# A change to a kernel

A Trainium2 kernel in raw Bass. Each change is traced through the code before it is run; then its result is given, and at the end why.

## The inputs

From the reference program:

~~~python
D_MODEL = 1024
BATCH = 1
SEQ = 512
DEPTH = 1
MEM_LEN = 256
HEAD_DIM = 64
ATTN_WIDTH = D_MODEL // 2
N_Q_HEADS = ATTN_WIDTH // HEAD_DIM
N_KV_HEADS = N_Q_HEADS // 4
Q_PER_KV = N_Q_HEADS // N_KV_HEADS
WINDOW = 128
BLOCK = 128
CONV_CH = D_MODEL // 4
CONV_WIDTH = 31
MEM_WIDTH = D_MODEL // 4
N_MEM_HEADS = MEM_WIDTH // HEAD_DIM
MIX_WIDTH = ATTN_WIDTH + CONV_CH + MEM_WIDTH
ROPE_THETA = 500000.0
ROPE_DIM = HEAD_DIM // 4
D_FF = 256 * math.ceil(8 * D_MODEL / 3 / 256)
EPS = 1e-6
Q_COLS = N_Q_HEADS * HEAD_DIM
KV_COLS = N_KV_HEADS * HEAD_DIM
GLU_COLS = 2 * CONV_CH
MQ_COLS = N_MEM_HEADS * HEAD_DIM
IN_COLS = Q_COLS + 2 * KV_COLS + GLU_COLS + MQ_COLS
SPLITS = [Q_COLS, Q_COLS + KV_COLS, Q_COLS + 2 * KV_COLS, Q_COLS + 2 * KV_COLS + GLU_COLS]
DEPTH_2 = 2
N_MIXERS = 2
N_HEADS = 16
N_KV_HEADS_2 = 4
GROUP = N_HEADS // N_KV_HEADS_2
IDX_HEADS = 8
IDX_DIM = 64
TOPK_MAX = 256
Q_BLOCK = 128
ROPE_THETA_2 = 10000.0
CONV_WIDTH_2 = 3
NORM_EPS = 1e-6
def setup_inputs(seed=0):
    out = dict(first_inputs(seed))
    for name, value in second_inputs(seed + 1).items():
        if name != "x":
            out[name + "_2"] = value
    return out
def setup_inputs(seed=0):
    import zlib
    import numpy as np
    out = dict(_drawn_inputs(seed))
    spreads = {}
    factors = {'g_q': 7.972,
     'g_k': 7.877,
     'sinks': 64.0,
     'b_dw': 3.859,
     'g_conv_ln': 2.918,
     'b_conv_ln': 8.0,
     'g_mem': 8.0,
     'g_mq': 8.0,
     'g_mk': 8.0,
     'norm1_g_2': 4.602,
     'norm2_g_2': 7.299,
     'attn_q_norm_g_2': 8.0,
     'attn_k_norm_g_2': 8.0,
     'idx_k_ln_g_2': 8.0,
     'idx_k_ln_b_2': 8.0}
    for name, (base, spread) in spreads.items():
        noise = np.random.default_rng([zlib.crc32(name.encode()), seed]).standard_normal(out[name].shape)
        drawn = base * np.exp(spread * noise) if base else spread * noise
        out[name] = __import__('jax').numpy.asarray(drawn.astype(out[name].dtype))
    for name, factor in factors.items():
        out[name] = (out[name] * factor).astype(out[name].dtype)
    return out
~~~

## The kernel

This version passes the check below. Parts that the changes do not touch are left out, as marked.

~~~python
from contextlib import ExitStack
import math
import numpy as np
import concourse.bass as bass
from concourse import mybir
ALU = mybir.AluOpType
ACT = mybir.ActivationFunctionType
F32 = mybir.dt.float32
F32R = mybir.dt.float32r
I32 = mybir.dt.int32
AX_X = mybir.AxisListType.X
P = 128
T = 512
D = 1024
KC = D // P
FF = 2816
FC = FF // P
M = 256
TT = T // P
# ... lines 20 to 26 stand in the diff
DOWN_JOBS = 4 * KC
ADA = 512
ADA_STEPS = 2 * 6 * D // ADA
ADA_PER_FFN = 8
CONV_A = 31
# ... lines 32 to 40 left out
NO_SINK = -3e38
# ... lines 42 to 59 left out
class Marks:
    def __init__(self, sem, keys):
        self.sem, self.keys, self.given = sem, list(keys), 0
        self.value = {k: n + 1 for n, k in enumerate(self.keys)}
        assert len(self.value) == len(self.keys)
    def at(self, key):
        assert self.keys[self.given] == key, (key, self.keys[self.given])
        self.given += 1
        return self.sem
def build(nc, A, out):
    ctx = ExitStack()
    with ctx:
        def sem(name):
            return ctx.enter_context(nc.semaphore(name))
        def keep(name, cols, dt=F32):
            return ctx.enter_context(nc.sbuf_tensor(name, [P, cols], dt))
        x = keep("x", KC * T)
        h_hi = keep("h_hi", KC * T, F32R)
        h_lo = keep("h_lo", KC * T, F32R)
# ... lines 79 to 85 left out
        ones = keep("ones", P)
# ... lines 87 to 90 left out
        flat = keep("flat", 3 * KC)
        tiny = keep("tiny", 2)
# ... lines 93 to 98 stand in the diff
            with ExitStack() as s:
                return [s.enter_context(nc.sbuf_tensor(n, [P, c], dt)) for n, c, dt in wanted]
        hid_hi, hid_lo = stage_memory([("hid_hi", FC * T, F32R), ("hid_lo", FC * T, F32R)])
        (matsA, memx, mh_hi, mh_lo, qA, kA, vA, mq, mk, mv, cosA, sinA, glu, conv, sig, smA, pA, pTA, qnA, hsA, hrA,
         ropA, zeroA) = stage_memory([
# ... lines 104 to 122 stand in the diff
            return t[:, k * width:(k + 1) * width]
        def col(name, n=0, count=1):
            at = COLS[name][0] + n
            return cols[:, at:at + count]
        def f32(ap):
            return ap.bitcast(F32)
# ... lines 129 to 135 stand in the diff
        for stage, count in (("ffn0", UP_JOBS + DOWN_JOBS), ("mixA", len(TILES_A)), ("outA", KC),
                             ("ffn1", UP_JOBS + DOWN_JOBS), ("mixB", len(TILES_B)), ("outB", KC),
# ... lines 138 to 140 left out
            at += count
        JOBS = at
# ... lines 143 to 149 stand in the diff
        w_lo_done = sem("w_lo_done")
        job_done = sem("job_done")
# ... lines 152 to 176 left out
        def has_norm(t):
            return t[:2] in ("kA", "qA", "mq", "mk", "kB", "qB", "ki")
        def has_rope(t):
# ... lines 180 to 187 stand in the diff
            for t in tiles:
# ... lines 189 to 204 stand in the diff
        u_negmax = Marks(sem("u_negmax"), UNITS)
        u_exp = Marks(sem("u_exp"), UNITS)
        u_inv = Marks(sem("u_inv"), UNITS)
        u_prob = Marks(sem("u_prob"), UNITS)
        u_turned = Marks(sem("u_turned"), UNITS)
# ... lines 210 to 217 stand in the diff
        i_sum = Marks(sem("i_sum"), IDX)
        TOPS = []
        for b in range(1, TT):
# ... lines 221 to 237 stand in the diff
            if n >= 0:
                eng.wait_ge(marks.sem, n + 1)
        block = ctx.enter_context(nc.Block())
        @block.sync
        def _(sp):
# ... lines 243 to 258 left out
            def project(stage, count):
                J = first_job[stage]
                with sp.Fori(0, count // 4) as i:
                    for s in range(4):
# ... lines 263 to 269 stand in the diff
            ffn(1)
            J = first_job["mixB"]
            for t, name in enumerate(TILES_B):
                width = KC * 8 if name == "wi" else WT
# ... lines 274 to 305 left out
        def _(pe):
# ... lines 307 to 363 left out
            def project(stage, r, ready_sem, ready, hi=h_hi, lo=h_lo):
                J = first_job[stage]
                with pe.Fori(0, KC // 4) as i:
                    for s in range(4):
# ... lines 368 to 371 left out
                        product(None, bank(s), [(weights(J + s, k), (chunk(hi, k), chunk(lo, k))) for k in range(KC)],
                                True, True)\
                            .then_inc(job_done, 1)
            def freed(tiles, m):
# ... lines 376 to 378 left out
                if is_token_major(t) or t == "ki" or t[0] == "g":
# ... lines 380 to 385 stand in the diff
                t, js = tiles[m], first_job[stage] + m
# ... lines 387 to 389 left out
                dest = bank(m % 4)
# ... lines 391 to 401 left out
                elif is_token_major(t):
                    width = 8 if t == "wi" else P
                    for q in range(TT):
                        mm = product(ready if q == 0 else None, dest[:, q * width:(q + 1) * width],
                                     [(moving(k, q * P, P), weights(js, k, width)) for k in range(KC)], True, True)
                else:
                    mm = product(ready, dest, [(weights(js, k), moving(k)) for k in range(KC)], True, True)
                mm.then_inc(job_done, 1)
# ... lines 410 to 445 stand in the diff
                U = UNITS.index(unit)
                after(pe, u_pt, unit)
                G = GROUPS.index((kind, j))
                if b == 0 and half == 0 and G >= 2:
                    after(pe, g_lo, GROUPS[G - 2])
                dest = bank(4 + G % 2)[half * HD:(half + 1) * HD, b * P:(b + 1) * P]
# ... lines 452 to 459 left out
            for m in range(len(TILES_A) + 2):
# ... lines 461 to 464 left out
                if m >= 2 and has_rope(TILES_A[m - 2]):
                    head_turn(TILES_A[m - 2], matsA, "pair_a", qnA)
                if m == 4:
# ... lines 468 to 481 stand in the diff
                if kind == "win":
# ... lines 483 to 488 left out
            def valuesA(unit):
                kind, j, b, half = unit
# ... lines 491 to 493 left out
                else:
                    vs = [mv[:, (j * MT + q) * P + half * HD:(j * MT + q) * P + (half + 1) * HD] for q in range(MT)]
# ... lines 496 to 501 stand in the diff
            ffn(1)
# ... lines 503 to 560 left out
        def _(act):
# ... lines 562 to 619 left out
            def tables(which, rop, sin, cos):
# ... lines 621 to 624 left out
                act.activation(cos[:, :], rop[:, T:2 * T], ACT.Sin, bias=tiny[:, 1:2], scale=-1.0)\
                    .then_inc(a_misc.at((which, "cos")), 1)
            def head_square(t, js, hs, src=None):
                n = h_sq.value[t] - 1
# ... lines 629 to 651 stand in the diff
                U = UNITS.index(unit)
                after(act, u_turned, unit)
                after_nth(act, u_out, U - 2)
                act.activation(pT[:, (U % 2) * width:(U % 2) * width + n], bank(2 + U % 2)[:, 0:n], ACT.Copy)\
                    .then_inc(u_pt.at(unit), 1)
            def group_high(kind, j, dest):
                G = GROUPS.index((kind, j))
# ... lines 659 to 678 stand in the diff
                act.activation(chunk(w_hi, j, WT), chunk(w_raw, j, WT), ACT.Copy).then_inc(w_hi_done, 1)
# ... lines 680 to 684 left out
            act.activation(qA[:, :], memx[:, :], ACT.Square).then_inc(a_misc.at("mem_sq"), 1)
            J = first_job["mixA"]
            for m in range(len(TILES_A) + 2):
                if m < len(TILES_A):
                    t = TILES_A[m]
# ... lines 690 to 696 stand in the diff
                        act.activation(dest, bank(m % 4)[:, 0:W], ACT.Copy).then_inc(evac.at(t), 1)
                    elif t[0] == "g":
                        act.wait_ge(job_done, J + m + 1 + RING)
# ... lines 700 to 707 stand in the diff
                        .then_inc(a_misc.at("mem_std"), 1)
# ... lines 709 to 728 stand in the diff
            project("outA", 2)
# ... lines 730 to 734 left out
            for m in range(len(TILES_B) + 2):
                if m < len(TILES_B):
# ... lines 737 to 741 left out
                    elif t == "wi":
                        act.wait_ge(job_done, J + m + 1 + RING)
                        act.activation(wi[:, :], bank(m % 4)[:, 0:TT * 8], ACT.Copy, scale=WI_SCALE)\
                            .then_inc(evac.at(t), 1)
                    elif t[:2] == "vB":
                        act.wait_ge(job_done, J + m + 1 + RING)
                        act.activation(chunk(vB, int(t[2])), bank(m % 4), ACT.Copy).then_inc(evac.at(t), 1)
                    elif has_norm(t):
                        head_square(t, J + m, hsB)
                if m == 1:
                    after(act, d_misc, "ki_ctr")
# ... lines 753 to 760 stand in the diff
                    for h in range(8):
                        I = IDX.index((b, h))
                        after(act, i_score, (b, h))
# ... lines 764 to 769 stand in the diff
            norm(5, modc[:, 6 * KC:7 * KC])
# ... lines 771 to 785 left out
        def _(dve):
# ... lines 787 to 898 left out
                dve.tensor_copy(two, one.bitcast(I32)).then_inc(did("pos"), 1)
# ... lines 900 to 910 left out
            def head_norm(t, js, gain, hr, dest, src=None, bias=None):
                W = M if t[:2] == "mk" else T
                after(dve, h_std, t)
                dve.reciprocal(hr[:, 0:W], hr[:, 0:W]).then_inc(h_rstd.at(t), 1)
                after(dve, h_rstd, t)
                if has_rope(t):
                    after_nth(dve, h_sin, h_rot.value[t] - 3)
                if bias is None:
                    dve.scalar_tensor_tensor(dest, bank(js % 4)[:, 0:W], gain, hr[:, 0:W], ALU.mult, ALU.mult)\
                        .then_inc(h_normed.at(t), 1)
                else:
                    dve.scalar_tensor_tensor(dest, src, gain, hr[:, 0:W], ALU.mult, ALU.mult)\
                        .then_inc(d_misc.at("ki_g"), 1)
                    after(dve, d_misc, "ki_g")
# ... lines 925 to 947 stand in the diff
                    dve.tensor_scalar(small[:, 4 + s:5 + s], small[:, s:s + 1], sink, -SCALE, ALU.max, ALU.mult)\
                        .then_inc(u_negmax.at(unit), 1)
                else:
                    dve.tensor_scalar(small[:, 4 + s:5 + s], small[:, s:s + 1], -SCALE, None, ALU.mult)\
# ... lines 952 to 958 stand in the diff
                dve.tensor_scalar(p[:, at:at + n], p[:, at:at + n], small[:, 12 + s:13 + s], None, ALU.mult)\
                    .then_inc(u_prob.at(unit), 1)
            def group_low(kind, j, dest):
                G = GROUPS.index((kind, j))
                after(dve, g_hi, (kind, j))
# ... lines 964 to 976 stand in the diff
            dve.memset(tiny[:, 1:2], math.pi / 2).then_inc(hid_done, 2)
# ... lines 978 to 999 left out
            dve.memset(glu[:, PAD_A + T:2 * PAD_A + T], 0.0)
# ... lines 1001 to 1018 stand in the diff
                    lead(J + m)
                    if t[0] == "a":
                        c = int(t[1])
                        after(dve, evac, f"g{c}")
# ... lines 1023 to 1032 stand in the diff
                    head_rope(t, qnA, ropA, sinA, cosA, kA[:, :] if t == "kA" else chunk(qA, int(t[2])))
                if m == 1:
                    after(dve, a_misc, "mem_sq")
                    dve.tensor_reduce(ssum[:, 0:M], qA[:, :].rearrange("p (k t) -> p t k", k=KC), AX_X, ALU.add)\
                        .then_inc(d_misc.at("mem_sum"), 1)
                if m == 6:
# ... lines 1039 to 1041 left out
                    for k in range(KC):
                        dve.scalar_tensor_tensor(chunk(memx, k, M), chunk(memx, k, M), col("g_mem", k), ssum[:, M:2 * M],
                                                 ALU.mult, ALU.mult).then_inc(d_misc.at(("mem", k)), 1)
                if m == 8:
# ... lines 1046 to 1078 stand in the diff
                      lambda kind, j: j if kind == "win" else 6 + j)
            project("outA", 2, whole)
# ... lines 1081 to 1123 left out
            for m in range(len(TILES_B) + 2):
                if m < len(TILES_B):
                    lead(J + m)
                if m == 1:
                    after(dve, p_misc, "ki_total")
                    dve.scalar_tensor_tensor(kraw[:, :], bank(6), -1.0 / HD, kraw[:, :], ALU.mult, ALU.add)\
                        .then_inc(d_misc.at("ki_ctr"), 1)
                if m == 2:
# ... lines 1132 to 1143 stand in the diff
                    t = TILES_B[m - 2]
                    whole_of = {"kB": kB, "qB": qB, "qi": qi}[t[:2]]
# ... lines 1146 to 1154 left out
                    take_top(3, range((m - 14) * 4, (m - 13) * 4))
            def maskB(unit):
# ... lines 1157 to 1168 stand in the diff
            gains(2, "n1_1", 7, 24)
# ... lines 1170 to 1213 left out
        for which, width, theta, n in ((2, 16, 500000.0, 0), (3, HD, 10000.0, 1)):
# ... lines 1215 to 1234 left out
def layout(v):
    a = {}
    mats, freq = matrices()
# ... lines 1238 to 1263 left out
    q, k, vv, u, mq = np.split(w, [512, 640, 768, 1280], axis=1)
# ... lines 1265 to 1271 stand in the diff
    w = g["attn_w_in_2"][0]
    q, k, vv, qi, ki, wi = np.split(w, [1024, 1280, 1536, 2048, 2112], axis=1)
# ... lines 1274 to 1297 left out
~~~

## The check

Each version is built for the chip and then run in the instruction-level simulator with its race detector on. The run must end, and the outputs must be finite and agree with the reference within bounds. A version can fail by a data race, a semaphore race, a deadlock, NaN or inf, wrong values, a read of memory that it has not written, or a refusal by the build. The simulator fills memory that was never written with NaN and refuses most reads of bytes that still belong to an earlier tile.

## Change 1, to the kernel above

~~~diff
--- before.py
+++ after.py
@@ -20,7 +20,7 @@
 MT = M // P
 HD = 64
 RING = 4
-LEAD = 2
+LEAD = 3
 WT = KC * P
 DOWN_CUTS = (0, 6, 12, 17, 22)
 UP_JOBS = 2 * FC
@@ -93,6 +93,8 @@
         sink8 = keep("sink8", 8)
         small = keep("small", 4 * 4)
         top8 = keep("top8", 8)
+        qstd = keep("qstd", 8 * 8)
+        qinv = keep("qinv", 8 * 8)
         wi = keep("wi", TT * 8)
         ps = ctx.enter_context(nc.psum_tensor("ps", [P, 8 * T], F32))
         def stage_memory(wanted):
@@ -104,19 +106,20 @@
             ("matsA", NMATS, F32), ("memx", KC * M, F32), ("mh_hi", KC * M, F32R), ("mh_lo", KC * M, F32R),
             ("qA", 4 * T, F32), ("kA", T, F32), ("vA", TT * P, F32), ("mq", 2 * T, F32), ("mk", 2 * M, F32),
             ("mv", 2 * MT * P, F32), ("cosA", T, F32), ("sinA", T, F32), ("glu", 2 * (PAD_A + T), F32),
-            ("conv", 2 * T, F32), ("sig", T, F32), ("smA", 2 * (M + 8), F32), ("pA", 3 * (M + 8), F32),
+            ("conv", 2 * T, F32), ("sig", T, F32), ("smA", 2 * (M + 8), F32), ("pA", 4 * (M + 8), F32),
             ("pTA", 2 * M, F32), ("qnA", 2 * T, F32), ("hsA", 2 * T, F32), ("hrA", T, F32), ("ropA", 2 * T, F32),
             ("zeroA", M, F32)])
         (matsB, qB, kB, vB, qi, ki, cosB, sinB, dmask, score, relu, smB, pB, pTB, qnB, hsB, hrB, ropB, kraw) = \
             stage_memory([
                 ("matsB", NMATS, F32), ("qB", 8 * T, F32), ("kB", 2 * T, F32), ("vB", TT * 2 * P, F32),
                 ("qi", 4 * T, F32), ("ki", T, F32), ("cosB", T, F32), ("sinB", T, F32), ("dmask", 9 * P, F32),
-                ("score", 9 * P, F32), ("relu", 2 * T, F32), ("smB", 2 * T, F32), ("pB", 3 * T, F32),
+                ("score", 9 * P, F32), ("relu", 2 * T, F32), ("smB", 2 * T, F32), ("pB", 4 * T, F32),
                 ("pTB", 2 * T, F32), ("qnB", 2 * T, F32), ("hsB", 2 * T, F32), ("hrB", T, F32), ("ropB", 2 * T, F32),
                 ("kraw", T, F32)])
         zc, c_sb, tap, y_hi, y_lo = stage_memory([
             ("zc", 2 * (PAD_B + T), F32), ("c_sb", 2 * T, F32), ("tap", 2 * T, F32), ("y_hi", KC * T, F32R),
             ("y_lo", KC * T, F32R)])
+        SCORE_BANKS = (0, 1, 6)
         def bank(n):
             return ps[:, n * T:(n + 1) * T]
         def chunk(t, k, width=T):
@@ -129,7 +132,7 @@
         UNITS_A = [("win", j, b, half) for j in range(4) for b in range(TT) for half in range(2)]
         UNITS_A += [("mem", j, b, half) for j in range(2) for b in range(TT) for half in range(2)]
         UNITS_B = [("dsa", j, b, half) for j in range(8) for b in range(TT) for half in range(2)]
-        TILES_A = ["vA", "kA", "qA0", "qA1", "qA2", "qA3", "g0", "a0", "g1", "a1", "mq0", "mq1",
+        TILES_A = ["g0", "a0", "g1", "a1", "vA", "kA", "qA0", "qA1", "qA2", "qA3", "mq0", "mq1",
                    "mk0", "mk1", "mv0", "mv1"]
         TILES_B = ["ki", "wi", "qi0", "qi1", "qi2", "qi3", "vB0", "vB1", "kB0", "kB1"] + [f"qB{t}" for t in range(8)]
         first_job, at = {}, 0
@@ -143,7 +146,7 @@
         WEIGHTS = {"outA": "w_out", "outB": "w_out_b", "outC": "w_out_c", "mixA": "w_mix", "mixB": "w_mix_b",
                    "mixC": "w_mix_c"}
         consts_in = sem("consts_in")
-        x_in = sem("x_in")
+        x_in = [sem(f"x_in{k}") for k in range(KC)]
         stage_in = sem("stage_in")
         w_in = [sem(f"w_in{s}") for s in range(RING)]
         w_hi_done = sem("w_hi_done")
@@ -180,8 +183,12 @@
             return t[:2] in ("kA", "qA", "kB", "qB", "ki", "qi")
         def is_token_major(t):
             return t[:2] in ("vA", "mv", "vB", "wi")
+        def is_query(t):
+            return t[:2] in ("qA", "mq", "qB")
         HEADS = [t for t in TILES_A + TILES_B if has_norm(t) or has_rope(t)]
-        NORMS = [t for t in HEADS if has_norm(t)]
+        NORMS = [t for t in HEADS if has_norm(t) and not is_query(t)]
+        SQUARES = [t for t in HEADS if has_norm(t)]
+        SCALED = [t for t in HEADS if is_query(t) or t[:2] == "qi"]
         ROPES = [t for t in HEADS if has_rope(t)]
         def in_step_order(tiles, late):
             keyed = []
@@ -189,16 +196,18 @@
                 lists = TILES_A if t in TILES_A else TILES_B
                 keyed.append((lists is TILES_B, lists.index(t) + (late if t == "ki" else 0), t))
             return [t for _, _, t in sorted(keyed, key=lambda k: k[:2])]
-        h_sq = Marks(sem("h_sq"), in_step_order(NORMS, 1.5))
-        h_sum = Marks(sem("h_sum"), in_step_order(NORMS, 1.5))
+        h_sq = Marks(sem("h_sq"), in_step_order(SQUARES, 1.5))
+        sq_read = Marks(sem("sq_read"), in_step_order(SQUARES, 1.5))
+        h_scaled = Marks(sem("h_scaled"), SCALED)
         h_std = Marks(sem("h_std"), in_step_order(NORMS, 1.5))
         h_rstd = Marks(sem("h_rstd"), in_step_order(NORMS, 1.5))
-        h_normed = Marks(sem("h_normed"), in_step_order(HEADS, 1.5))
+        h_normed = Marks(sem("h_normed"), in_step_order(NORMS, 1.5))
         h_rot = Marks(sem("h_rot"), in_step_order(ROPES, 1.5))
         h_sin = Marks(sem("h_sin"), in_step_order(ROPES, 1.5))
         h_roped = Marks(sem("h_roped"), in_step_order(ROPES, 1.5))
         evac = Marks(sem("evac"), [t for t in TILES_A + TILES_B if is_token_major(t) or t == "ki" or t[0] == "g"])
         glu_done = Marks(sem("glu_done"), ["a0", "a1"])
+        QUERIES = [t for t in TILES_A if is_query(t)], [t for t in TILES_B if is_query(t)]
         UNITS = UNITS_A + UNITS_B
         u_score = Marks(sem("u_score"), UNITS)
         u_masked = Marks(sem("u_masked"), UNITS)
@@ -210,8 +219,8 @@
         u_pt = Marks(sem("u_pt"), UNITS)
         u_out = Marks(sem("u_out"), UNITS)
         GROUPS = [("win", j) for j in range(4)] + [("mem", j) for j in range(2)] + [("dsa", j) for j in range(8)]
-        g_hi = Marks(sem("g_hi"), ["c0", "c1"] + GROUPS)
-        g_lo = Marks(sem("g_lo"), ["c0", "c1"] + GROUPS)
+        g_hi = Marks(sem("g_hi"), GROUPS[:1] + ["c0", "c1"] + GROUPS[1:])
+        g_lo = Marks(sem("g_lo"), GROUPS[:1] + ["c0", "c1"] + GROUPS[1:])
         IDX = [(b, h) for b in range(1, TT) for h in range(8)]
         i_score = Marks(sem("i_score"), IDX)
         i_relu = Marks(sem("i_relu"), IDX)
@@ -221,17 +230,19 @@
             TOPS += [(b, "tri")] + [(b, r, s) for r in range(ROUNDS) for s in ("max", "take")] + [(b, "mask")]
         top = Marks(sem("top"), TOPS)
         TAB = ["ang", "turns", "whole", "r1", "r2", "r3", "clamp"]
+        d_conv = Marks(sem("d_conv"), [(t, c) for t in range(CONV_A) for c in range(2)])
         d_misc = Marks(sem("d_misc"),
                        [("tabA", s) for s in ["pos"] + TAB] + ["mem_sum", "mem_rstd"] +
                        [("mem", k) for k in range(KC)] + ["mem_lo"] +
-                       [("conv", t, c) for t in range(CONV_A) for c in range(2)] +
-                       ["ctr0", "ctr1", "conv_rstd", "conv_n0", "conv_n1", "geff0", "geff1"] +
-                       [("tabB", s) for s in ["pos"] + TAB] + ["ki_ctr", "ki_g", "geff2", "geff3"])
+                       ["qinvA", "ctr0", "ctr1", "conv_rstd", "conv_n0", "conv_n1", "geff0", "geff1"] +
+                       [("tabB", s) for s in ["pos"] + TAB] + ["ki_ctr", "ki_g", "qinvB", "geff2", "geff3"])
         a_misc = Marks(sem("a_misc"),
-                       ["sink8", ("tabA", "sin"), ("tabA", "abs"), ("tabA", "cos"), "mem_sq", "mem_std", "mem_hi",
+                       ["sink8", ("tabA", "sin"), ("tabA", "abs"), ("tabA", "cos"), "mem_sq", "mem_std", "mem_hi", "stdA",
                         "conv_sq0", "conv_sq1", "conv_std", "conv_y0", "conv_y1",
-                        ("tabB", "sin"), ("tabB", "abs"), ("tabB", "cos")])
+                        ("tabB", "sin"), ("tabB", "abs"), ("tabB", "cos"), "stdB"])
         p_misc = Marks(sem("p_misc"), ["mem_total", "conv_total", "conv_var", "ki_total"])
+        def turned_of(t, qn):
+            return chunk(qn, (h_rot.value[t] - 1) % 2)
         def after(eng, marks, key):
             eng.wait_ge(marks.sem, marks.value[key])
         def after_nth(eng, marks, n):
@@ -263,7 +274,7 @@
                         load(J + s, i, 4, tile_of(WEIGHTS[stage], i * 4 + s))
             sp.dma_start(cols[:, :], A["cols"]).then_inc(consts_in, 16)
             for k in range(KC):
-                sp.dma_start(chunk(x, k), A["x"][k]).then_inc(x_in, 16)
+                sp.dma_start(chunk(x, k), A["x"][k]).then_inc(x_in[k], 16)
             ffn(0)
             project("mixA", len(TILES_A))
             project("outA", KC)
@@ -380,6 +391,8 @@
                     after(pe, evac, t)
                 elif t[0] == "a":
                     after(pe, glu_done, t)
+                elif is_query(t) or t[:2] == "qi":
+                    after(pe, h_scaled, t)
                 else:
                     after(pe, h_normed, t)
             def tile_job(tiles, stage, m, n_norm):
@@ -410,36 +423,53 @@
             def head_sum(t, mats):
                 after(pe, h_sq, t)
                 n = h_sq.value[t] - 1
-                after_nth(pe, h_std, n - 1)
+                hs = hsA if mats is matsA else hsB
+                if is_query(t):
+                    if t == "qB0":
+                        after(pe, h_std, "kB1")
+                    q = QUERIES[t[1] == "B"].index(t)
+                    for b in range(TT):
+                        at = q * 2 * TT + b * 2
+                        mm = pe.matmul(bank(4 if t[1] == "B" else 7)[:, at:at + 2],
+                                       hs[:, (n % 2) * T + b * P:(n % 2) * T + (b + 1) * P], mats[:, P:2 * P:HD],
+                                       start=True, stop=True)
+                    mm.then_inc(sq_read.at(t), 1)
+                    return
+                after_nth(pe, h_std, h_std.value[t] - 2)
                 W = M if t[:2] == "mk" else T
-                pe.matmul(bank(4)[:, 0:W], mats[:, P:2 * P], (hsA if mats is matsA else hsB)[:, (n % 2) * T:(n % 2) * T + W],
-                          start=True, stop=True).then_inc(h_sum.at(t), 1)
+                pe.matmul(bank(4)[:, 0:W], mats[:, P:2 * P], hs[:, (n % 2) * T:(n % 2) * T + W],
+                          start=True, stop=True).then_inc(sq_read.at(t), 1)
             def head_turn(t, mats, which, qn):
-                after(pe, h_normed, t)
+                after(pe, h_scaled if t in h_scaled.value else h_normed, t)
                 n = h_rot.value[t] - 1
                 after_nth(pe, h_sin, n - 1)
                 at = MATS[which][0]
                 pe.matmul(bank(5), mats[:, at:at + P], chunk(qn, n % 2), start=True, stop=True)\
                     .then_inc(h_rot.at(t), 1)
             def attention(units, sc, tr, pv):
-                for u in range(len(units) + 3):
+                for u in range(len(units) + 4):
                     if u < len(units):
                         sc(units[u])
-                    if 2 <= u < len(units) + 2:
-                        tr(units[u - 2])
-                    if u >= 3:
-                        pv(units[u - 3])
+                    if 3 <= u < len(units) + 3:
+                        tr(units[u - 3])
+                    if u >= 4:
+                        pv(units[u - 4])
+                    if units is UNITS_A and u == 3:
+                        conv_sums("conv_total", conv)
+                    if units is UNITS_A and u == 7:
+                        after(pe, a_misc, "conv_sq1")
+                        conv_sums("conv_var", hsA)
             def unit_score(unit, q, k, n):
                 U = UNITS.index(unit)
-                after_nth(pe, u_masked, U - 2)
-                pe.matmul(bank(U % 2)[:, 0:n], q, k, start=True, stop=True).then_inc(u_score.at(unit), 1)
+                after_nth(pe, u_masked, U - 3)
+                pe.matmul(bank(SCORE_BANKS[U % 3])[:, 0:n], q, k, start=True, stop=True).then_inc(u_score.at(unit), 1)
             def unit_turn(unit, p, width, mats, n):
                 U = UNITS.index(unit)
                 after(pe, u_prob, unit)
                 after_nth(pe, u_pt, U - 2)
                 for c in range(n // P):
                     mm = pe.transpose(bank(2 + U % 2)[:, c * P:(c + 1) * P],
-                                      p[:, (U % 3) * width + c * P:(U % 3) * width + (c + 1) * P], mats[:, 0:P])
+                                      p[:, (U % 4) * width + c * P:(U % 4) * width + (c + 1) * P], mats[:, 0:P])
                 mm.then_inc(u_turned.at(unit), 1)
             def unit_values(unit, pT, width, vs):
                 kind, j, b, half = unit
@@ -468,14 +498,12 @@
                     after(pe, d_misc, "mem_sum")
                     pe.matmul(bank(6)[:, 0:M], ones[:, :], ssum[:, 0:M], start=True, stop=True)\
                         .then_inc(p_misc.at("mem_total"), 1)
-            after(pe, d_misc, ("conv", CONV_A - 1, 1))
-            for c in range(2):
-                mm = pe.matmul(bank(6), ones[:, :], chunk(conv, c), start=c == 0, stop=c == 1)
-            mm.then_inc(p_misc.at("conv_total"), 1)
-            after(pe, a_misc, "conv_sq1")
-            for c in range(2):
-                mm = pe.matmul(bank(7), ones[:, :], chunk(hsA, c), start=c == 0, stop=c == 1)
-            mm.then_inc(p_misc.at("conv_var"), 1)
+            def conv_sums(what, src):
+                after(pe, d_conv, (CONV_A - 1, 1))
+                after(pe, a_misc, "stdA")
+                for c in range(2):
+                    mm = pe.matmul(bank(7), ones[:, :], chunk(src, c), start=c == 0, stop=c == 1)
+                mm.then_inc(p_misc.at(what), 1)
             def scoreA(unit):
                 kind, j, b, half = unit
                 rows = slice(half * HD, (half + 1) * HD)
@@ -496,6 +524,7 @@
                 unit_values(unit, pTA, M, vs)
             after(pe, h_roped, "qA3")
             after(pe, h_normed, "mk1")
+            after(pe, h_scaled, "mq1")
             after(pe, evac, "mv1")
             attention(UNITS_A, scoreA, turnA, valuesA)
             project("outA", 2, g_lo.sem, g_lo.value[("mem", 1)])
@@ -629,23 +658,36 @@
                 if src is None:
                     act.wait_ge(job_done, js + 1 + RING)
                 W = M if t[:2] == "mk" else T
-                after_nth(act, h_sum, n - 2)
+                after_nth(act, sq_read, n - 2)
                 act.activation(hs[:, (n % 2) * T:(n % 2) * T + W], bank(js % 4)[:, 0:W] if src is None else src,
                                ACT.Square).then_inc(h_sq.at(t), 1)
+            def head_scale(t, js, gain, dest):
+                if has_norm(t):
+                    after(act, h_sq, t)
+                else:
+                    act.wait_ge(job_done, js + 1 + RING)
+                if has_rope(t):
+                    after_nth(act, h_sin, h_rot.value[t] - 3)
+                    after_nth(act, h_rot, h_rot.value[t] - 3)
+                act.activation(dest, bank(js % 4), ACT.Copy, scale=gain).then_inc(h_scaled.at(t), 1)
+            def query_std(which, count):
+                after(act, sq_read, QUERIES[which == "B"][-1])
+                act.activation(qstd[:, 0:count], bank(4 if which == "B" else 7)[:, 0:count], ACT.Sqrt, bias=tiny[:, 0:1],
+                               scale=1.0 / HD).then_inc(a_misc.at("std" + which), 1)
             def head_std(t, hr):
                 n = h_sq.value[t] - 1
-                after(act, h_sum, t)
-                if n:
-                    after(act, h_normed, h_sq.keys[n - 1])
+                after(act, sq_read, t)
+                if h_std.value[t] > 1:
+                    after(act, h_normed, h_std.keys[h_std.value[t] - 2])
                 W = M if t[:2] == "mk" else T
                 act.activation(hr[:, 0:W], bank(4)[:, 0:W], ACT.Sqrt, bias=tiny[:, 0:1], scale=1.0 / HD)\
                     .then_inc(h_std.at(t), 1)
             def exp_unit(unit, sm, p, width, n):
                 U = UNITS.index(unit)
                 after(act, u_negmax, unit)
-                after_nth(act, u_turned, U - 3)
+                after_nth(act, u_turned, U - 4)
                 s = U % 4
-                act.activation(p[:, (U % 3) * width:(U % 3) * width + n], sm[:, (U % 2) * width:(U % 2) * width + n],
+                act.activation(p[:, (U % 4) * width:(U % 4) * width + n], sm[:, (U % 2) * width:(U % 2) * width + n],
                                ACT.Exp, bias=small[:, 4 + s:5 + s], scale=SCALE, accum_out=small[:, 8 + s:9 + s])\
                     .then_inc(u_exp.at(unit), 1)
             def keep_turned(unit, pT, width, n):
@@ -659,20 +701,22 @@
                 after(act, u_out, (kind, j, TT - 1, 1))
                 act.activation(chunk(h_hi, dest), bank(4 + G % 2), ACT.Copy).then_inc(g_hi.at((kind, j)), 1)
             def attention(units, sm, p, width, pT, pT_width, size, dest):
-                for u in range(len(units) + 4):
+                for u in range(len(units) + 5):
                     if u < len(units):
                         kind, j, b, half = units[u]
                         exp_unit(units[u], sm, p, width, size(units[u]) + (1 if kind == "win" else 0))
-                    if 2 <= u < len(units) + 2:
-                        keep_turned(units[u - 2], pT, pT_width, size(units[u - 2]))
-                    if u >= 4 and units[u - 4][2:] == (TT - 1, 1):
-                        kind, j = units[u - 4][:2]
+                    if 3 <= u < len(units) + 3:
+                        keep_turned(units[u - 3], pT, pT_width, size(units[u - 3]))
+                    if u >= 5 and units[u - 5][2:] == (TT - 1, 1):
+                        kind, j = units[u - 5][:2]
                         group_high(kind, j, dest(kind, j))
+                    if units is UNITS_A:
+                        conv_part(u)
             act.wait_ge(consts_in, 16)
             act.activation(c_act[:, :], col("c", 0, KC), ACT.Silu).then_inc(prep, 1)
             act.activation(sink8[:, :], col("sinks", 0, 8), ACT.Copy, scale=1.0 / SCALE).then_inc(a_misc.at("sink8"), 1)
-            act.wait_ge(x_in, 16 * KC)
             for j in range(KC):
+                act.wait_ge(x_in[j], 16)
                 square_x(0, j, j % 2)
             for j in range(LEAD):
                 act.wait_ge(w_in[j], 16)
@@ -690,7 +734,7 @@
                     lead(J + m)
                     if has_norm(t):
                         head_square(t, J + m, hsA)
-                    elif t[:2] in ("vA", "mv"):
+                    if t[:2] in ("vA", "mv"):
                         act.wait_ge(job_done, J + m + 1 + RING)
                         W = T if t == "vA" else M
                         dest = vA[:, :] if t == "vA" else chunk(mv, int(t[2]), M)
@@ -700,8 +744,14 @@
                         if t == "g1":
                             after(act, glu_done, "a0")
                         act.activation(sig[:, :], bank(m % 4), ACT.Sigmoid).then_inc(evac.at(t), 1)
-                if 1 <= m and m - 1 < len(TILES_A) and has_norm(TILES_A[m - 1]):
+                if 1 <= m and m - 1 < len(TILES_A) and TILES_A[m - 1] in h_std.value:
                     head_std(TILES_A[m - 1], hrA)
+                if m < len(TILES_A) and is_query(TILES_A[m]):
+                    t = TILES_A[m]
+                    head_scale(t, J + m, col("g_q" if t[0] == "q" else "g_mq"),
+                               turned_of(t, qnA) if t[0] == "q" else chunk(mq, int(t[2])))
+                if m == 13:
+                    query_std("A", 8 * len(QUERIES[0]))
                 if m == 5:
                     after(act, p_misc, "mem_total")
                     act.activation(ssum[:, M:2 * M], bank(6)[:, 0:M], ACT.Sqrt, bias=tiny[:, 0:1], scale=1.0 / D)\
@@ -709,20 +759,24 @@
                 if m == 7:
                     after(act, d_misc, ("mem", KC - 1))
                     act.activation(mh_hi[:, :], memx[:, :], ACT.Copy).then_inc(a_misc.at("mem_hi"), 1)
-            for c in range(2):
-                after(act, d_misc, f"ctr{c}")
-                act.activation(chunk(hsA, c), chunk(conv, c), ACT.Square).then_inc(a_misc.at(f"conv_sq{c}"), 1)
-            after(act, p_misc, "conv_var")
-            act.activation(hrA[:, :], bank(7), ACT.Sqrt, bias=tiny[:, 0:1], scale=1.0 / (2 * P))\
-                .then_inc(a_misc.at("conv_std"), 1)
-            for c in range(2):
-                after(act, d_misc, f"conv_n{c}")
-                act.activation(chunk(conv, c), chunk(conv, c), ACT.Silu, bias=col("cln_b", c))\
-                    .then_inc(a_misc.at(f"conv_y{c}"), 1)
+            def conv_part(u):
+                if u == 5:
+                    for c in range(2):
+                        after(act, d_misc, f"ctr{c}")
+                        act.activation(chunk(hsA, c), chunk(conv, c), ACT.Square).then_inc(a_misc.at(f"conv_sq{c}"), 1)
+                if u == 8:
+                    after(act, p_misc, "conv_var")
+                    act.activation(hrA[:, :], bank(7), ACT.Sqrt, bias=tiny[:, 0:1], scale=1.0 / (2 * P))\
+                        .then_inc(a_misc.at("conv_std"), 1)
+                if u == 12:
+                    for c in range(2):
+                        after(act, d_misc, f"conv_n{c}")
+                        act.activation(chunk(conv, c), chunk(conv, c), ACT.Silu, bias=col("cln_b", c))\
+                            .then_inc(a_misc.at(f"conv_y{c}"), 1)
+                    for c in range(2):
+                        after(act, a_misc, f"conv_y{c}")
+                        act.activation(chunk(h_hi, 4 + c), chunk(conv, c), ACT.Copy).then_inc(g_hi.at(f"c{c}"), 1)
             act.wait_ge(job_done, J + len(TILES_A) + RING)
-            for c in range(2):
-                after(act, a_misc, f"conv_y{c}")
-                act.activation(chunk(h_hi, 4 + c), chunk(conv, c), ACT.Copy).then_inc(g_hi.at(f"c{c}"), 1)
             attention(UNITS_A, smA, pA, M + 8, pTA, M,
                       lambda u: P if u[0] == "win" and u[2] == 0 else 2 * P,
                       lambda kind, j: j if kind == "win" else 6 + j)
@@ -753,8 +807,11 @@
                     head_square("ki", J, hsB, src=kraw[:, :])
                 if m == 2:
                     head_std("ki", hrB)
-                if 2 <= m <= len(TILES_B) and has_norm(TILES_B[m - 1]):
+                if 2 <= m <= len(TILES_B) and TILES_B[m - 1] in h_std.value:
                     head_std(TILES_B[m - 1], hrB)
+                if m < len(TILES_B) and TILES_B[m][:2] in ("qB", "qi"):
+                    t = TILES_B[m]
+                    head_scale(t, J + m, col("g_q2") if t[:2] == "qB" else 1.0, turned_of(t, qnB))
                 if 8 <= m <= 10:
                     b = m - 7
                     n = (b + 1) * P
@@ -764,6 +821,7 @@
                         after_nth(act, i_sum, I - 2)
                         act.activation(relu[:, (I % 2) * T:(I % 2) * T + n], bank(6 + I % 2)[:, 0:n], ACT.Relu)\
                             .then_inc(i_relu.at((b, h)), 1)
+            query_std("B", 8 * len(QUERIES[1]))
             attention(UNITS_B, smB, pB, T, pTB, T, lambda u: (u[2] + 1) * P, lambda kind, j: j)
             project("outB", 4)
             ffn(2, modc[:, 3 * KC:4 * KC])
@@ -925,23 +983,27 @@
                     dve.tensor_scalar(dest, dest, bias, None, ALU.add).then_inc(h_normed.at(t), 1)
             def head_rope(t, qn, rop, sin, cos, dest):
                 n = h_rot.value[t] - 1
-                after(dve, h_normed, t)
+                after(dve, h_scaled if t in h_scaled.value else h_normed, t)
                 after_nth(dve, h_roped, n - 1)
                 dve.tensor_tensor(chunk(rop, 0), chunk(qn, n % 2), cos[:, :], ALU.mult)
                 after(dve, h_rot, t)
                 dve.tensor_tensor(chunk(rop, 1), bank(5), sin[:, :], ALU.mult).then_inc(h_sin.at(t), 1)
                 after(dve, h_sin, t)
                 dve.tensor_tensor(dest, chunk(rop, 0), chunk(rop, 1), ALU.add).then_inc(h_roped.at(t), 1)
-            def turned_of(t, qn):
-                return chunk(qn, (h_rot.value[t] - 1) % 2)
-            def mask_unit(unit, sm, width, mask, n, sink):
+            def query_inverse(which, count):
+                after(dve, a_misc, "std" + which)
+                dve.reciprocal(qinv[:, 0:count], qstd[:, 0:count]).then_inc(d_misc.at("qinv" + which), 1)
+                after(dve, d_misc, "qinv" + which)
+            def mask_unit(unit, sm, width, mask, n, sink, tile):
                 U = UNITS.index(unit)
                 s, at = U % 4, (U % 2) * width
                 after(dve, u_score, unit)
                 after_nth(dve, u_exp, U - 2)
                 if sink is not None:
                     dve.tensor_copy(sm[:, at + n:at + n + 1], sink)
-                dve.tensor_tensor_reduce(sm[:, at:at + n], bank(U % 2)[:, 0:n], mask, 1.0, NO_SINK, ALU.add, ALU.max,
+                q = tile * 2 * TT + unit[2] * 2 + unit[3]
+                dve.tensor_tensor_reduce(sm[:, at:at + n], bank(SCORE_BANKS[U % 3])[:, 0:n], mask, qinv[:, q:q + 1],
+                                         NO_SINK, ALU.add, ALU.max,
                                          small[:, s:s + 1]).then_inc(u_masked.at(unit), 1)
                 after(dve, u_masked, unit)
                 if sink is not None:
@@ -952,7 +1014,7 @@
                         .then_inc(u_negmax.at(unit), 1)
             def weigh_unit(unit, p, width, n):
                 U = UNITS.index(unit)
-                s, at = U % 4, (U % 3) * width
+                s, at = U % 4, (U % 4) * width
                 after(dve, u_exp, unit)
                 dve.reciprocal(small[:, 12 + s:13 + s], small[:, 8 + s:9 + s]).then_inc(u_inv.at(unit), 1)
                 after(dve, u_inv, unit)
@@ -964,13 +1026,15 @@
                 dve.tensor_tensor(chunk(h_lo, dest), bank(4 + G % 2), f32(chunk(h_hi, dest)), ALU.subtract)\
                     .then_inc(g_lo.at((kind, j)), 1)
             def attention(units, mask, weigh, dest):
-                for u in range(len(units) + 5):
+                for u in range(len(units) + 6):
                     if u < len(units):
                         mask(units[u])
                     if 1 <= u < len(units) + 1:
                         weigh(units[u - 1])
-                    if u >= 5 and units[u - 5][2:] == (TT - 1, 1):
-                        kind, j = units[u - 5][:2]
+                    if units is UNITS_A:
+                        conv_part(u)
+                    if u >= 6 and units[u - 6][2:] == (TT - 1, 1):
+                        kind, j = units[u - 6][:2]
                         group_low(kind, j, dest(kind, j))
             dve.memset(ones[:, :], 1.0).then_inc(job_done, RING)
             dve.memset(tiny[:, 0:1], EPS).then_inc(w_lo_done, RING)
@@ -1001,18 +1065,18 @@
             dve.memset(zeroA[:, :], 0.0)
             after(dve, a_misc, ("tabA", "cos"))
             J = first_job["mixA"]
-            GAINS = {"kA": "g_k", "qA": "g_q", "mq": "g_mq", "mk": "g_mk"}
+            GAINS = {"kA": "g_k", "mk": "g_mk"}
             taps = [(t, c) for t in range(CONV_A) for c in range(2)]
             def conv_tap(t, c):
                 src = glu[:, c * (PAD_A + T) + t:c * (PAD_A + T) + t + T]
                 w = col("w_dw", c * CONV_A + t)
                 if t == 0:
                     dve.tensor_scalar(chunk(conv, c), src, w, col("b_dw", c), ALU.mult, ALU.add)\
-                        .then_inc(d_misc.at(("conv", t, c)), 1)
+                        .then_inc(d_conv.at((t, c)), 1)
                 else:
-                    after(dve, d_misc, ("conv", t - 1, c))
+                    after(dve, d_conv, (t - 1, c))
                     dve.scalar_tensor_tensor(chunk(conv, c), src, w, chunk(conv, c), ALU.mult, ALU.add)\
-                        .then_inc(d_misc.at(("conv", t, c)), 1)
+                        .then_inc(d_conv.at((t, c)), 1)
             for m in range(len(TILES_A) + 2):
                 if m < len(TILES_A):
                     t = TILES_A[m]
@@ -1023,10 +1087,9 @@
                         dve.wait_ge(job_done, J + m + 1 + RING)
                         dve.tensor_tensor(glu[:, c * (PAD_A + T) + PAD_A:(c + 1) * (PAD_A + T)], sig[:, :], bank(m % 4),
                                           ALU.mult).then_inc(glu_done.at(t), 1)
-                if m >= 1 and m - 1 < len(TILES_A) and has_norm(TILES_A[m - 1]):
+                if m >= 1 and m - 1 < len(TILES_A) and TILES_A[m - 1] in h_normed.value:
                     t = TILES_A[m - 1]
-                    dest = {"mq": lambda: chunk(mq, int(t[2])), "mk": lambda: chunk(mk, int(t[2]), M)}.get(
-                        t[:2], lambda: turned_of(t, qnA))()
+                    dest = chunk(mk, int(t[2]), M) if t[:2] == "mk" else turned_of(t, qnA)
                     head_norm(t, J + m - 1, col(GAINS[t[:2]]), hrA, dest)
                 if m >= 2 and has_rope(TILES_A[m - 2]):
                     t = TILES_A[m - 2]
@@ -1046,33 +1109,38 @@
                     after(dve, a_misc, "mem_hi")
                     dve.tensor_tensor(mh_lo[:, :], memx[:, :], f32(mh_hi[:, :]), ALU.subtract)\
                         .then_inc(d_misc.at("mem_lo"), 1)
-                if m == 10:
+                if m == 4:
                     after(dve, glu_done, "a1")
-                if m >= 10:
-                    for t, c in taps[(m - 10) * 8:(m - 9) * 8]:
+                if m >= 4:
+                    for t, c in taps[(m - 4) * 5:(m - 3) * 5]:
                         conv_tap(t, c)
-            after(dve, p_misc, "conv_total")
-            for c in range(2):
-                dve.scalar_tensor_tensor(chunk(conv, c), bank(6), -1.0 / (2 * P), chunk(conv, c), ALU.mult, ALU.add)\
-                    .then_inc(d_misc.at(f"ctr{c}"), 1)
-            after(dve, a_misc, "conv_std")
-            dve.reciprocal(hrA[:, :], hrA[:, :]).then_inc(d_misc.at("conv_rstd"), 1)
-            after(dve, d_misc, "conv_rstd")
-            for c in range(2):
-                dve.scalar_tensor_tensor(chunk(conv, c), chunk(conv, c), col("cln_g", c), hrA[:, :], ALU.mult, ALU.mult)\
-                    .then_inc(d_misc.at(f"conv_n{c}"), 1)
-            for c in range(2):
-                after(dve, g_hi, f"c{c}")
-                dve.tensor_tensor(chunk(h_lo, 4 + c), chunk(conv, c), f32(chunk(h_hi, 4 + c)), ALU.subtract)\
-                    .then_inc(g_lo.at(f"c{c}"), 1)
+            query_inverse("A", 8 * len(QUERIES[0]))
+            def conv_part(u):
+                if u == 4:
+                    after(dve, p_misc, "conv_total")
+                    for c in range(2):
+                        dve.scalar_tensor_tensor(chunk(conv, c), bank(7), -1.0 / (2 * P), chunk(conv, c), ALU.mult,
+                                                 ALU.add).then_inc(d_misc.at(f"ctr{c}"), 1)
+                if u == 10:
+                    after(dve, a_misc, "conv_std")
+                    dve.reciprocal(hrA[:, :], hrA[:, :]).then_inc(d_misc.at("conv_rstd"), 1)
+                    after(dve, d_misc, "conv_rstd")
+                    for c in range(2):
+                        dve.scalar_tensor_tensor(chunk(conv, c), chunk(conv, c), col("cln_g", c), hrA[:, :], ALU.mult,
+                                                 ALU.mult).then_inc(d_misc.at(f"conv_n{c}"), 1)
+                if u == 14:
+                    for c in range(2):
+                        after(dve, g_hi, f"c{c}")
+                        dve.tensor_tensor(chunk(h_lo, 4 + c), chunk(conv, c), f32(chunk(h_hi, 4 + c)), ALU.subtract)\
+                            .then_inc(g_lo.at(f"c{c}"), 1)
             def maskA(unit):
                 kind, j, b, half_ = unit
                 if kind == "win":
                     lo, n = (P, P) if b == 0 else (0, 2 * P)
                     at = MATS["mask"][0] + lo
-                    mask_unit(unit, smA, M + 8, matsA[:, at:at + n], n, sink8[:, j + 4 * half_:j + 4 * half_ + 1])
+                    mask_unit(unit, smA, M + 8, matsA[:, at:at + n], n, sink8[:, j + 4 * half_:j + 4 * half_ + 1], j)
                 else:
-                    mask_unit(unit, smA, M + 8, zeroA[:, :], M, None)
+                    mask_unit(unit, smA, M + 8, zeroA[:, :], M, None, 4 + j)
             after(dve, a_misc, "sink8")
             attention(UNITS_A, maskA,
                       lambda u: weigh_unit(u, pA, M + 8, P if u[0] == "win" and u[2] == 0 else 2 * P),
@@ -1132,12 +1200,8 @@
                     head_norm("ki", J, col("ln_g"), hrB, turned_of("ki", qnB), src=kraw[:, :], bias=col("ln_b"))
                 if 2 <= m <= len(TILES_B):
                     t = TILES_B[m - 1]
-                    if has_norm(t):
-                        head_norm(t, J + m - 1, col("g_k2" if t[0] == "k" else "g_q2"), hrB, turned_of(t, qnB))
-                    elif has_rope(t):
-                        dve.wait_ge(job_done, J + m + RING)
-                        after_nth(dve, h_sin, h_rot.value[t] - 3)
-                        dve.tensor_copy(turned_of(t, qnB), bank((J + m - 1) % 4)).then_inc(h_normed.at(t), 1)
+                    if t in h_normed.value:
+                        head_norm(t, J + m - 1, col("g_k2"), hrB, turned_of(t, qnB))
                 if m == 3:
                     head_rope("ki", qnB, ropB, sinB, cosB, ki[:, :])
                 if m >= 3 and has_rope(TILES_B[m - 2]):
@@ -1157,12 +1221,13 @@
                 _, j, b, half_ = unit
                 if b == 0:
                     at = MATS["mask"][0] + P
-                    mask_unit(unit, smB, T, matsB[:, at:at + P], P, None)
+                    mask_unit(unit, smB, T, matsB[:, at:at + P], P, None, j)
                 else:
                     if j == 0 and half_ == 0:
                         after(dve, top, (b, "mask"))
                     n = (b + 1) * P
-                    mask_unit(unit, smB, T, dmask[:, starts[b]:starts[b] + n], n, None)
+                    mask_unit(unit, smB, T, dmask[:, starts[b]:starts[b] + n], n, None, j)
+            query_inverse("B", 8 * len(QUERIES[1]))
             attention(UNITS_B, maskB, lambda u: weigh_unit(u, pB, T, (u[2] + 1) * P), lambda kind, j: j)
             project("outB", 4, modc[:, 2 * KC:3 * KC])
             ffn(2, geff[:, KC:2 * KC], modc[:, 3 * KC:4 * KC], modc[:, 5 * KC:6 * KC])
@@ -1265,7 +1330,7 @@
     order = [h for j in range(4) for h in (j, j + 4)]
     ua, ug = u[:, 0:2 * P], u[:, 2 * P:]
     q = heads_apart(q, 1, order)
-    w = np.concatenate([vv, k, q, ug[:, :P], ua[:, :P], ug[:, P:], ua[:, P:], mq, g["w_mem_kv"][0]], axis=1)
+    w = np.concatenate([ug[:, :P], ua[:, :P], ug[:, P:], ua[:, P:], vv, k, q, mq, g["w_mem_kv"][0]], axis=1)
     a["w_mix"] = tiles(w)
     w = g["w_out"][0]
     a["w_out"] = tiles(np.concatenate([heads_apart(w[:512], 0, order), w[512:]], axis=0))
~~~

### Trace

1. Hunks in order.
- `LEAD` goes from 2 to 3.
- New `qstd`, `qinv` (64 columns each); `pA`, `pB` grow from 3 to 4 slots; `SCORE_BANKS = (0, 1, 6)`.
- `TILES_A` puts g0,a0,g1,a1 first; `w_mix` columns follow.
- `x_in` becomes 8 semaphores.
- `NORMS` loses the queries; `h_sum` becomes `sq_read`; new `h_scaled`, `d_conv`; `g_hi`/`g_lo` keys are reordered, `d_misc` loses the conv taps and gains `qinvA`, `qinvB`, `a_misc` gains `stdA`, `stdB`.
- PE: query sums go to bank 7 (A) or 4 (B), attention lags by one more unit, conv sums move into it on bank 7.
- ACT: `head_scale`, `query_std`, `conv_part`.
- DVE: `query_inverse`, `qinv` as the scale of the mask reduce, conv taps from m=4, `conv_part`.

2. Space. `keep` grows by 512 bytes. Stage B grows by 2048 and stage A by 1056, but the ffn stage alone takes 2*22*512*4 = 180224 bytes across its two tensors, 90112 each. Stage B's named tensors other than `matsB` come to about 83 KiB, so the shared stage is still sized by ffn. The full total cannot be formed.

3. Tiles and weights. `first_job["mixA"]` is 44+32 = 76 and mixB is 176; both are 0 mod 4, so `bank(js % 4)` equals PE's `bank(m % 4)`. The new concatenation ug,ua,ug,ua,vv,k,q,mq,kv matches the list. mk0 stays at index 12, after `mem_lo` at DVE m=8.

4. Are the query banks released safely? `freed` waits `h_scaled`; `head_scale` waits `h_sq` first, so both ACT reads of the bank precede the release. Keys in `SCALED` (qA0..3, mq0, mq1, qi0..3, qB0..7) match ACT's loop order.

5. `sq_read` slots: squares run kA=0, qA0=1 … mq1=6, mk0=7, mk1=8. ACT for mk1 waits value 7, which is mq1, given by PE one step after tile 11. `query_std("A")` at m=13 waits the same value, so it closes. `head_std` of mk0 waits `h_normed` of kA through `h_std.keys`, which frees hrA; bank 4 is guarded by `h_std.value[t] - 2`.

6. The sums' geometry: lhsT is 128 rows by 128 tokens, rhs is `mats[:, P:2 * P:HD]`, two columns, one per head. The output at q*8+b*2 ends at column 47 in A and 63 in B. The mask reads `tile * 2 * TT + unit[2] * 2 + unit[3]`, with tile j or 4+j: the same index. A start flag here clears bits only; by the Trainium skill's page on PSUM the earlier columns' data stay.

7. Does normalising after rope keep the values? Rope mixes within a head, so a per-token, per-head factor commutes; `g_q` is applied before rope as before. The reduce now multiplies by a [P,1] scale instead of 1.0. If that factor also covers the mask, it is positive and the masked entries stay very low unless the mask sits near the float limit; the mask values are not printed. The Trainium skill does not say the operand form of this reduce; its VectorE page allows pointer scalars generally.

8. `qn` slots now written by ACT: qA1 (value 3, slot 0) waits `h_sin` and `h_rot` ≥ 1, kA's. `h_sin` follows the cosine read on DVE, whose queue is FIFO; `h_rot` covers PE's read. Could ACT wait on DVE in a ring? ACT m=7 needs DVE's rope of kA at m=7, needing PE's turn at m=7, needing `h_normed` of kA from DVE m=6. DVE m=6 needs `mem_std` of ACT m=5; DVE m=8 needs `mem_hi` of ACT m=7. No ring.

9. The same in B at m=10: ACT runs `head_std` kB1, then scales qB0 (waits kB0's `h_sin`), then relu for b=3. DVE norms kB1, ropes kB0. PE must turn kB0 before blocking on relu for b=3. PE's mixB loop is left out; in mixA's loop the turn precedes the extra work, but this order in B is unproven.

10. Leads. With LEAD 3, a step's lead needs job m-1 complete, if the slot guard is written with the constant; that guard is not printed. Job m-1 needs the release of tile m-5, given by step m-4. No ring in the printed part.

11. Attention, A. PE at u=3: `sc(3)` waits `u_masked` of 0, `tr(0)` waits `u_prob` 0, then conv_total. ACT exp 4 waits `u_turned` 0, given at PE u=3. `keep_turned(u-3)` waits `u_out` of u-5, given at PE u-1. Slot U%4 of p is rewritten only after `u_turned` U-4. Middle trip u=20: pv of unit 16 waits `g_lo` of win0, given at DVE u=13. Last trips drain: ACT handles unit 47's group at u=52, DVE at u=53, both within range.

12. Conv chain: total PE u=3, ctr DVE u=4, squares ACT u=5, variance PE u=7, std ACT u=8, normalise DVE u=10, Silu ACT u=12, low part DVE u=14. Each wait between engines looks back at least one trip. The second write of bank 7 follows `conv_sq1`, which follows both reads of the first total. hsA was last read for mk1, waited by `head_std`.

13. Mark order: ACT u=12 calls `group_high` for win0 before `conv_part`; DVE gives win0 at 13 and c0,c1 at 14. This matches `GROUPS[:1] + ["c0", "c1"]`. `d_misc` runs mem_lo, qinvA, ctr0; `a_misc` mem_hi (7), stdA (13), conv_sq0. 62 taps at 5 per m end at m=16.

14. Banks at the seams. Bank 6 in A: `mem_std` read it at ACT m=5, and PE waits `h_normed` mk1, later than that. Bank 6 in B at unit 50 must follow relu 22; PE's last tile release waits `h_scaled` qB3, ACT m=13, after relu at m=10. Units 48, 49 use banks 0, 1 of qB6, qB7, released by `h_scaled`. Bank 4 in B: qB0 waits `h_std` kB1; values rewrite it only after `u_pt`, later on ACT than `query_std`. Bank 7 in A after ffn0: that stage's readers are left out, so this one stays open, though the mix needs ffn0's finished x.

15. x loads: ACT waits each `x_in[j]` before its square. Other readers of x are hidden, but the first norm needs all eight squares.

16. Weighing. Nothing printed yields a certain fault. The riskiest new access is bank 6 as a third score bank, closed by `after_nth(pe, u_masked, U - 3)` and the release waits. Residual risk lies in the reduce's pointer scale, PE's order in mixB, and bank 7 after ffn0. A pass is the forecast.

Verdict before the run: it passes the check (chance of passing: 75 in 100).

### Result

The version passed the check.

## Why change 1 passed

A near version deadlocked:

~~~text
DeadlockException: Deadlock detected!
simulate(): machine quiescent with 30 timeline(s) still parked — deadlock:
  Core 0: DVE waits for ACT, ACT waits for DVE.
  The program has branches, so an instruction said to be still to come may never run.
  Core 0: DVE is stuck at I-9720 (Reciprocal, kernel.py:973): h_std (Sem146) is 5 and must be >= 6. ACT I-6815 (Activation, kernel.py:683) would add 1, but comes 3 instructions after I-6811, where ACT is stuck.
[cut]
~~~

From that version to this one:

~~~diff
--- before.py
+++ after.py
@@ -735,9 +735,5 @@
                     if has_norm(t):
                         head_square(t, J + m, hsA)
-                    if t[:2] == "qA":
-                        head_scale(t, J + m, col("g_q"), turned_of(t, qnA))
-                    elif t[:2] == "mq":
-                        head_scale(t, J + m, col("g_mq"), chunk(mq, int(t[2])))
-                    elif t[:2] in ("vA", "mv"):
+                    if t[:2] in ("vA", "mv"):
                         act.wait_ge(job_done, J + m + 1 + RING)
                         W = T if t == "vA" else M
@@ -751,4 +747,8 @@
                 if 1 <= m and m - 1 < len(TILES_A) and TILES_A[m - 1] in h_std.value:
                     head_std(TILES_A[m - 1], hrA)
+                if m < len(TILES_A) and is_query(TILES_A[m]):
+                    t = TILES_A[m]
+                    head_scale(t, J + m, col("g_q" if t[0] == "q" else "g_mq"),
+                               turned_of(t, qnA) if t[0] == "q" else chunk(mq, int(t[2])))
                 if m == 13:
                     query_std("A", 8 * len(QUERIES[0]))
@@ -803,8 +803,4 @@
                     elif has_norm(t):
                         head_square(t, J + m, hsB)
-                    if t[:2] == "qB":
-                        head_scale(t, J + m, col("g_q2"), turned_of(t, qnB))
-                    elif t[:2] == "qi":
-                        head_scale(t, J + m, 1.0, turned_of(t, qnB))
                 if m == 1:
                     after(act, d_misc, "ki_ctr")
@@ -814,4 +810,7 @@
                 if 2 <= m <= len(TILES_B) and TILES_B[m - 1] in h_std.value:
                     head_std(TILES_B[m - 1], hrB)
+                if m < len(TILES_B) and TILES_B[m][:2] in ("qB", "qi"):
+                    t = TILES_B[m]
+                    head_scale(t, J + m, col("g_q2") if t[:2] == "qB" else 1.0, turned_of(t, qnB))
                 if 8 <= m <= 10:
                     b = m - 7
~~~

The narrow place is ACT's step m = 10 of mixB. Scaling qB0 waits `after_nth(act, h_sin, h_rot.value[t] - 3)`, which is kB0's `h_sin`. DVE gives that in `head_rope` of kB0, also at m = 10, but only after `head_norm` of kB1, which waits `after(dve, h_std, t)`. `h_std` runs kA 1, mk0 2, mk1 3, ki 4, kB0 5, kB1 6. ACT must therefore issue `head_std(TILES_B[m - 1], hrB)` for kB1 before scaling qB0, and this version does.

The near version scaled qB0 straight after its square, ahead of `head_std`. Its message shows DVE at a Reciprocal with `h_std` "is 5 and must be >= 6", while ACT's I-6815, which would add 1, comes after I-6811, where ACT is stuck. That fits kB1. I-6811 is likely the scale's `h_sin` wait; the message does not name its semaphore.

The rule comes from the code and the message: each engine meets its waits in program order, so a wait must not precede an increment that its own giver needs. ACT and DVE queues are strict FIFO on the skill pages.

The trace in hindsight. The forecast was right. Step 9 decided it: it has ACT run "`head_std` kB1, then scales qB0" and DVE norm kB1 before roping kB0, exactly the order whose reversal deadlocked. It did not say that the reversal closes a ring, and step 16 ranked bank 6 as the riskiest access instead. Step 2 is false in its numbers: 2*22*512*4 is 90112 bytes for both ffn tensors, 45056 each. Stage B's other tensors come to 84992 bytes, which leaves only 5120 for `matsB`, whose width is not printed, so step 2 does not show that ffn still sizes the stage. Steps 8 (`mem_std`), 9 (PE's mixB loop), 10 (slot guard), 14 (tile release before attention, bank 7 after ffn0) and 15 rest partly on left-out lines; step 7 leaves the mask reduce's operand form and the mask values open. The pass settles, in the simulator, the PE order in mixB, bank 7 and the reduce's values; the chip is not run.

To carry over. When a tile's work moves to another engine in a software-pipelined loop, list each engine's waits and increments within one step. Check that an increment the other engine needs for the previous tile is issued before the new wait on that engine.
